# A change to a kernel

A Trainium2 kernel in raw Bass. Each change is traced through the code before it is run; then its result is given, and at the end why.

## The inputs

From the reference program:

~~~python
D_MODEL = 1024
BATCH = 1
SEQ = 1024
DEPTH = 1
PLE_DIM = 256
GDN_HEADS = 4
GDN_HEAD_DIM = 128
GDN_WIDTH = GDN_HEADS * GDN_HEAD_DIM
GDN_CONV = 4
GDN_CHUNK = 64
SB_HEADS = 8
SB_HEAD_DIM = 64
SB_WIDTH = SB_HEADS * SB_HEAD_DIM
SB_BLOCK = 128
D_MIX = GDN_WIDTH + SB_WIDTH
IN_COLS = 4 * GDN_WIDTH + 2 * GDN_HEADS + 3 * SB_WIDTH
N_GROUPS = 8
EXPERTS_PER_GROUP = 8
N_EXPERTS = N_GROUPS * EXPERTS_PER_GROUP
TOP_K = 2
D_EXPERT = D_MODEL // 4
MOE_BLOCK = 128
EPS = 1e-6
kernel_name = 'hybrid_gdn_stickbreak_hmoe_block'
_drawn_inputs = setup_inputs
def setup_inputs(seed: int = 0) -> dict:
    key = jax.random.key(seed)
    ks = jax.random.split(key, 22)
    f32 = jnp.float32
    def normal(k, shape, scale):
        return jax.random.normal(k, shape, f32) * scale
    def gain(k, shape):
        return 1.0 + 0.02 * jax.random.normal(k, shape, f32)
    return {
        'x': normal(ks[0], (BATCH, SEQ, D_MODEL), 1.0),
        'p': normal(ks[1], (DEPTH, BATCH, SEQ, PLE_DIM), 1.0),
        'ln_mix': gain(ks[2], (DEPTH, D_MODEL)),
        'w_in': normal(ks[3], (DEPTH, D_MODEL, IN_COLS), D_MODEL ** -0.5),
        'conv_w': normal(ks[4], (DEPTH, GDN_CONV, 3 * GDN_WIDTH), GDN_CONV ** -0.5),
        'a_log': jnp.log(jax.random.uniform(ks[5], (DEPTH, GDN_HEADS), f32, 1.0, 16.0)),
        'dt_bias': normal(ks[6], (DEPTH, GDN_HEADS), 0.1),
        'gdn_norm_w': gain(ks[7], (DEPTH, GDN_HEAD_DIM)),
        'sb_norm_w': gain(ks[8], (DEPTH, SB_HEAD_DIM)),
        'w_out': normal(ks[9], (DEPTH, D_MIX, D_MODEL), D_MIX ** -0.5),
        'ln_moe': gain(ks[10], (DEPTH, D_MODEL)),
        'w_router_group': normal(ks[11], (DEPTH, D_MODEL, N_GROUPS), D_MODEL ** -0.5),
        'b_router_group': normal(ks[12], (DEPTH, N_GROUPS), 0.01),
        'w_router_expert': normal(ks[13], (DEPTH, D_MODEL, N_EXPERTS), D_MODEL ** -0.5),
        'b_router_expert': normal(ks[14], (DEPTH, N_EXPERTS), 0.01),
        'w_expert_gate': normal(ks[15], (DEPTH, N_EXPERTS, D_MODEL, D_EXPERT), D_MODEL ** -0.5),
        'w_expert_up': normal(ks[16], (DEPTH, N_EXPERTS, D_MODEL, D_EXPERT), D_MODEL ** -0.5),
        'w_expert_down': normal(ks[17], (DEPTH, N_EXPERTS, D_EXPERT, D_MODEL), D_EXPERT ** -0.5),
        'ln_ple': gain(ks[18], (DEPTH, D_MODEL)),
        'w_ple_gate': normal(ks[19], (DEPTH, D_MODEL, D_MODEL), D_MODEL ** -0.5),
        'w_ple_proj': normal(ks[20], (DEPTH, PLE_DIM, D_MODEL), PLE_DIM ** -0.5),
        'ln_final': gain(ks[21], (D_MODEL,)),
    }
def setup_inputs(seed=0):
    import zlib
    import numpy as np
    out = dict(_drawn_inputs(seed))
    spreads = {}
    factors = {'a_log': 5.089,
     'dt_bias': 8.0,
     'gdn_norm_w': 5.471,
     'sb_norm_w': 3.176,
     'ln_moe': 3.077,
     'b_router_group': 6.598,
     'b_router_expert': 6.183,
     'ln_ple': 8.0,
     'ln_final': 2.748}
    for name, (base, spread) in spreads.items():
        noise = np.random.default_rng([zlib.crc32(name.encode()), seed]).standard_normal(out[name].shape)
        drawn = base * np.exp(spread * noise) if base else spread * noise
        out[name] = jnp.asarray(drawn.astype(out[name].dtype))
    for name, factor in factors.items():
        out[name] = (out[name] * factor).astype(out[name].dtype)
    return out
~~~

## The kernel

This version passes the check below. Parts that the changes do not touch are left out, as marked.

~~~python
import numpy as np
import concourse.bass as bass
from concourse import mybir
from contextlib import ExitStack
F32 = mybir.dt.float32
BF16 = mybir.dt.bfloat16
I32 = mybir.dt.int32
U32 = mybir.dt.uint32
ALU = mybir.AluOpType
ACT = mybir.ActivationFunctionType
AX = mybir.AxisListType
ds = bass.ds
P = 128
SEQ, D = 1024, 1024
NT = SEQ // P
KT = D // P
GH, GD, CONV = 4, 128, 4
GW = GH * GD
SH, SD = 8, 64
SW = SH * SD
# ... lines 21 to 25 left out
NQK = 2 * GH
NQKV = 3 * GH
NSQK = 2 * SW // P
# ... lines 29 to 35 stand in the diff
    consts = {
# ... lines 37 to 55 stand in the diff
    NCT = NQKV + NSQK
    NZ = GW + 2 * GH
    ZH = NZ // 2
    rows_v = rows_d.rearrange("(n t h) p -> t n (h p)", n=3, t=NT)
    with ExitStack() as ctx:
        sb = lambda n, s, d=F32: ctx.enter_context(nc.sbuf_tensor(n, s, d))
        pb = lambda n, s, d=F32: ctx.enter_context(nc.psum_tensor(n, s, d))
        sems = []
        def sem(n):
            sems.append(nc.alloc_semaphore(n))
            return sems[-1]
# ... lines 67 to 69 left out
        u_sb = sb("u_sb", [P, 2, CONV - 1 + SEQ])
        cacc = sb("cacc", [P, SEQ])
# ... lines 72 to 86 left out
        g = sb("g_dec", [P, TH])
        dl = sb("dl", [P, TH])
        egc = sb("egc", [P, TH])
        rt = sb("rt", [P, NT, NQK])
# ... lines 91 to 101 stand in the diff
        ps_gate = pb("ps_gate", [P, 512])
        pst = [ps[1][:].rearrange("p (k n) -> p k n", k=KT), psk[:].rearrange("p a (k n) -> p (a k) n", n=P)]
        ps_taps = ps_small[:, 0:CONV * NQKV]
        psn = ps_small[:, 64:64 + NT * NQK].rearrange("p (t c) -> p t c", t=NT)
        p_cum = ps_gate[:, 0:2 * TH].rearrange("p (a i) -> p a i", a=2)
# ... lines 107 to 111 left out
        y_stored = [sem("y_stored_even"), sem("y_stored_odd")]
        ch_done, ch_copied, conv_done, conv_step, silu_done, sqr_done, ssq_done = (sem(n) for n in (
            "ch_done", "ch_copied", "conv_done", "conv_step", "silu_done", "sqr_done", "ssq_done"))
        wz_in, wv_in, ones_done, pad_done, tok_done, tok_read, z_stored = (sem(n) for n in (
            "wz_in", "wv_in", "ones_done", "pad_done", "tok_done", "tok_read", "z_stored"))
        hp_in, upto_in, v_step, a_step, pe_cum, rows_tr, rows_ok, rows_st = (sem(n) for n in (
            "hp_in", "upto_in", "v_step", "a_step", "pe_cum", "rows_tr", "rows_ok", "rows_st"))
# ... lines 119 to 124 stand in the diff
            def _(sp):
                def load_w(ct):
# ... lines 127 to 132 stand in the diff
                        sp.dma_start(ident[:], A["c_ident"]).then_inc(const_in, 16)
                        sp.dma_start(lnw[:], A["ln_mix"][0].rearrange("(p k) -> p k", k=KT)).then_inc(const_in, 16)
# ... lines 135 to 139 left out
                sp.dma_start(hp[:, 0, :], A["a_log"][0:1, :].to_broadcast([P, GH])).then_inc(hp_in, 16)
                sp.dma_start(hp[:, 1, :], A["dt_bias"][0:1, :].to_broadcast([P, GH])).then_inc(hp_in, 16)
                sp.dma_start(upto[:], A["c_upto"]).then_inc(upto_in, 16)
                for ct in range(NCT):
# ... lines 144 to 146 left out
                    if ct == NQK:
                        sp.wait_ge(tok_done, 2 * NT)
                        sp.dma_start(w_tok[:, :, 0:SW], w_v[:, :, C_SV:C_SV + SW]).then_inc(wv_in, 16)
                        sp.wait_ge(tok_read, 2 * NT)
                        sp.dma_start(S["z_d"].rearrange("(t p) n -> p t n", p=P), z_sb).then_inc(z_stored, 16)
                    if ct < NQKV:
                        sp.wait_ge(silu_done, ct + 1)
                        sp.dma_start(qkv_d[ct * P:(ct + 1) * P, :], y_sb[:, ct % 2]).then_inc(y_stored[ct % 2], 16)
                    else:
                        sp.wait_ge(ch_copied, ct + 1)
                        sp.dma_start(sqk_d[(ct - NQKV) * P:(ct - NQKV + 1) * P, :], y_sb[:, ct % 2]).then_inc(y_stored[ct % 2], 16)
                    if ct == NQK + 2:
                        sp.wait_ge(rows_ok, 1)
                        sp.dma_start(rows_d, rows_sb[:]).then_inc(rows_st, 16)
# ... lines 161 to 173 stand in the diff
                def transposes(t):
                    pe.wait_ge(xn_done, t + 1)
# ... lines 176 to 197 left out
                def token_rows(m, t, bank, c0, n):
                    if m >= 2:
                        pe.wait_ge(tok_read, m - 1)
                    for k in range(KT):
# ... lines 202 to 207 stand in the diff
                    transposes(t)
                project(0, 0)
# ... lines 210 to 223 left out
                for ct in range(NQK, NCT):
# ... lines 225 to 231 left out
                    if ct == NQK + 2:
# ... lines 233 to 238 stand in the diff
            @block.scalar
            def _(act):
# ... lines 241 to 247 left out
                def conv_and_silu(ct):
# ... lines 249 to 252 left out
                    act.activation(u_sb[:, s, CONV - 1:], ps[s][:], ACT.Copy).then_inc(ch_copied, 1)
                    act.wait_ge(conv_done, ct + 1)
                    if ct >= 2:
                        act.wait_ge(y_stored[s], 16 * (ct // 2))
                    act.activation(y_sb[:, s], cacc[:], ACT.Silu).then_inc(silu_done, 1)
# ... lines 258 to 263 left out
                for t in range(NT):
                    act.wait_ge(tok_done, 2 * t + 1)
                    act.activation(z_sb[:, t, 0:ZH], psk[:, 0, 0:ZH], ACT.Silu).then_inc(tok_read, 1)
                    act.wait_ge(tok_done, 2 * t + 2)
                    act.activation(z_sb[:, t, ZH:GW], psk[:, 1, 0:GW - ZH], ACT.Silu)
                    act.activation(ba_sb[:, t, :], psk[:, 1, GW - ZH:ZH], ACT.Copy).then_inc(tok_read, 1)
# ... lines 270 to 275 left out
                act.wait_ge(tok_read, 2 * NT)
# ... lines 277 to 280 left out
                conv_and_silu(NQK + 1)
# ... lines 282 to 284 left out
                act.activation(col_last[:], p_cum[:, 1, :], ACT.Exp).then_inc(a_step, 1)
# ... lines 286 to 303 stand in the diff
            @block.vector
            def _(dve):
                dve.memset(ones[:], 1.0).then_inc(ones_done, 1)
                for s in range(2):
                    dve.memset(u_sb[:, s, 0:CONV - 1], 0.0).then_inc(pad_done, 1)
# ... lines 309 to 311 left out
                for t in range(NT + 1):
# ... lines 313 to 317 left out
                    if t >= 1:
                        dve.wait_ge(tr_done, t)
                        dve.tensor_tensor(hT[:, :, (t - 1) * P:t * P], pst[(t - 1) % 2],
                                          lnw[:].unsqueeze(2).to_broadcast([P, KT, P]), ALU.mult).then_inc(hT_done, 1)
                def convolve(ct):
# ... lines 323 to 326 left out
                    dve.tensor_scalar(cacc[:], u_sb[:, s, CONV - 1:], taps[:, CONV - 1, ct:ct + 1], None, ALU.mult).then_inc(conv_step, 1)
                    for i in range(CONV - 1):
                        dve.wait_ge(conv_step, ct * (CONV - 1) + i + 1)
                        dve.scalar_tensor_tensor(cacc[:], u_sb[:, s, i:i + SEQ], taps[:, i, ct:ct + 1], cacc[:],
                                                 ALU.mult, ALU.add).then_inc(conv_step if i < CONV - 2 else conv_done, 1)
# ... lines 332 to 341 left out
                dve.wait_ge(tok_read, 2 * NT)
# ... lines 343 to 346 left out
                dve.wait_ge(ssq_done, NQK)
# ... lines 348 to 371 left out
                convolve(NQK + 2)
# ... lines 373 to 378 stand in the diff
                    row = lambda n: row_b[:, s, n, :].rearrange("p (h i) -> p h i", h=GH)
                    b3 = lambda v: v[:, hs].unsqueeze(2).to_broadcast([P, GH, P])
                    dve.wait_ge(row_in[s], 16 * (c // 2 + 1))
                    if c >= 2:
                        dve.wait_ge(mat_done, c - 1)
                    dve.tensor_tensor(dec[:, s], row(0), b3(cols[:, 0, :]), ALU.subtract).then_inc(diff_step, 1)
# ... lines 385 to 387 left out
                    dve.tensor_tensor(dec[:, s], dec[:, s], b3(r_k), ALU.mult).then_inc(dk_done, 1)
# ... lines 389 to 394 stand in the diff
                pool.wait_ge(nh_done, 1)
                for t in range(NT):
                    pool.wait_ge(ss_done, t + 1)
                    pool.tensor_scalar(rsx[:, t:t + 1], ssx[:, t:t + 1], 1.0 / D, EPS, ALU.mult, ALU.add).then_inc(ms_done, 1)
                    pool.wait_ge(ms_done, t + 1)
                    pool.tensor_tensor(rsx[:, t:t + 1], rsx[:, t:t + 1], neghalf[:], ALU.pow).then_inc(rs_done, 1)
                for c in range(NT):
                    s = c % 2
                    hs = slice(c * GH, (c + 1) * GH)
                    pool.wait_ge(egr_done, c + 1)
                    pool.wait_ge(row_in[s], 16 * (c // 2 + 1))
                    pool.tensor_tensor(row_q[:, hs], egr[:, s], row_b[:, s, 1, :].rearrange("p (h i) -> p h i", h=GH), ALU.mult).then_inc(rq_done, 1)
                    pool.wait_ge(mat_done, c + 1)
# ... lines 408 to 423 stand in the diff
    with ExitStack() as ctx:
        sb = lambda n, s, d=F32: ctx.enter_context(nc.sbuf_tensor(n, s, d))
        pb = lambda n, s, d=F32: ctx.enter_context(nc.psum_tensor(n, s, d))
        sem = lambda n: ctx.enter_context(nc.semaphore(n))
        gst = sb("gst", [P, 2, NQKV, P])
        LT, X, XT, Y = (sb(n, [P, GH, P]) for n in ("LT", "X", "XT", "Y"))
        QKT, vb, kd, qe, R, VN = (sb(n, [P, GH, P]) for n in ("QKT", "vb", "kd", "qe", "Rr", "VN"))
        St, Sg = sb("St", [P, GH, P]), sb("Sg", [P, GH, P])
        GA, GB, GC = (pb(n, [P, GH, P]) for n in ("GA", "GB", "GC"))
# ... lines 433 to 443 left out
        chunk_in = [sem("chunk_in0"), sem("chunk_in1")]
# ... lines 445 to 462 stand in the diff
            with e.Fori(0, NT // 2) as j:
                for s in range(2):
                    body(j, s, 2 * j + s)
        with nc.Block() as block:
            @block.sync
            def _(sp):
# ... lines 469 to 474 stand in the diff
                with sp.Fori(0, NT // 2 - 1) as j:
                    for s in range(2):
                        i = 2 * j + s
                        sp.wait_ge(S_ok, i + 2)
                        sp.wait_ge(log_done, i * NS + NS)
                        sp.sem_inc(passed, 1)
                        sp.wait_ge(qe_ok, i + 1)
                        sp.sem_inc(passed, 1)
                        load(i + 2, s)
            @block.tensor
            def _(pe):
                hd = lambda x, h: x[:, h, :]
                def logits(i, s, j, k):
                    t, c0, c1 = STRIPS[k]
# ... lines 489 to 497 left out
                def transposes(i, k):
                    t, c0, c1 = STRIPS[k]
# ... lines 500 to 504 left out
                def weighted(i, k):
                    t, c0, c1 = STRIPS[k]
# ... lines 507 to 509 left out
                    first = c1 == (t + 1) * P
                    n = (c1 - c0) // P
                    for b in range(n):
                        last = pe.matmul(OB[:, t, :], wT[:, k % 2, b * P:(b + 1) * P], v_sb[:, c0 // P + b, ds(i * SD, SD)],
                                         start=first and b == 0, stop=c0 == 0 and b == n - 1)
# ... lines 515 to 526 stand in the diff
                        last.then_inc(qk_done, 1)
                    elif piece == "vt_kt":
# ... lines 529 to 559 stand in the diff
                            last = pe.matmul(GA[:, h, :], hd(k, h), St[:, h, :], start=True, stop=True)
# ... lines 561 to 567 stand in the diff
                    elif piece == "ods":
                        pe.wait_ge(qe_ok, i + 1)
                        pe.wait_ge(VN_ok, i + 1)
                        for h in range(GH):
                            pe.matmul(GB[:, h, :], qe[:, h, :], St[:, h, :], start=True, stop=False)
                            last = pe.matmul(GB[:, h, :], QKT[:, h, :], VN[:, h, :], start=False, stop=True)
                        last.then_inc(o_done, 1)
                        for h in range(GH):
                            last = pe.matmul(GA[:, h, :], kd[:, h, :], VN[:, h, :], start=True, stop=True)
                        last.then_inc(ds_done, 1)
                pe.wait_ge(setup, 3)
                pe.wait_ge(pool_step, 4)
# ... lines 580 to 585 stand in the diff
                            logits(i, s, j, k)
                        for p in pieces_at(2 * k):
# ... lines 588 to 596 left out
            def _(act):
                flat = lambda x: x[:].rearrange("p h n -> p (h n)")
                def breaks(i, k):
                    t, c0, c1 = STRIPS[k]
# ... lines 601 to 605 left out
                def evacuate(i, k):
                    t, c0, c1 = STRIPS[k]
                    n = c1 - c0
                    act.wait_ge(tr_done, i * NS + (k + 4))
                    act.wait_ge(pv_done, i * NS + (k + 1))
                    act.activation(wT[:, k % 2, 0:n], TB[k % 2][:, 0:n], ACT.Copy).then_inc(ev_done, 1)
                def delta(piece, i):
# ... lines 613 to 621 stand in the diff
                    elif piece == "ods":
                        act.wait_ge(o_done, i + 1)
                        act.activation(mx[:, ds(i, 1), 0:GW].rearrange("p a n -> p (a n)"), flat(GB), ACT.Copy).then_inc(O_ok, 1)
                act.sem_inc(sig_done, 2)
                act.sem_inc(ev_done, 2)
                act.sem_inc(at_done, 1)
                act.sem_inc(O_ok, 1)
                def body(j, s, i):
# ... lines 630 to 639 left out
                    act.activation(mx[:, :, ds(i * SD + GW, SD)], OB[:], ACT.Copy).then_inc(at_done, 1)
                both(body, act)
            @block.vector
            def _(dve):
                dve.memset(St[:], 0.0).then_inc(setup, 1)
                for n in range(2):
                    dve.memset(Pm[:, n, SEQ:SEQ + 1], 1.0).then_inc(setup, 1)
                dve.wait_ge(setup, 3)
                dve.sem_inc(S_ok, 1)
                dve.wait_ge(mask_in, 16)
                def scan(i, k):
                    t, c0, c1 = STRIPS[k]
# ... lines 652 to 654 left out
                    if t >= 4 and c0 == 0:
                        dve.wait_ge(scan_done, i * NS + k)
                    out = Pm[:, t % 2, o + c0:o + c1]
                    dve.tensor_tensor_scan(out[:, ::-1], rem[:, k % 2, 0:n][:, ::-1], rem[:, k % 2, 0:n][:, ::-1],
                                           Pm[:, t % 2, o + c1:o + c1 + 1], ALU.mult, ALU.bypass).then_inc(scan_done, 1)
# ... lines 660 to 668 stand in the diff
                        dve.wait_ge(vt_done, i + 1)
# ... lines 670 to 693 stand in the diff
                        dve.wait_ge(ks_done, i + 1)
                        for h in range(GH):
                            last = dve.scalar_tensor_tensor(R[:, h, :], GA[:, h, :], coef[:, ds(i * GH + h, 1)], vb[:, h, :], ALU.mult, ALU.add)
                        last.then_inc(R_ok, 1)
                    elif piece == "ods":
                        dve.wait_ge(ds_done, i + 2)
                        dve.wait_ge(Sg_ok, i + 1)
                        dve.tensor_tensor(St[:], Sg[:], GA[:], ALU.add).then_inc(S_ok, 1)
# ... lines 702 to 708 left out
                            delta(p, j, s, i)
                both(body, dve)
# ... lines 711 to 716 stand in the diff
                pool.affine_select(out=negb[:], in_=negb[:], compare_op=ALU.is_gt, fill=-1e30, base=0,
                                   pattern=[[-1, P]], channel_multiplier=1).then_inc(pool_step, 1)
                pool.affine_select(out=identb[:], in_=identb[:], compare_op=ALU.not_equal, fill=1.0, base=0,
                                   pattern=[[-1, P]], channel_multiplier=1).then_inc(pool_step, 1)
                pool.wait_ge(pool_step, 4)
                def weights(i, k):
                    t, c0, c1 = STRIPS[k]
                    n = c1 - c0
                    o = SEQ - (t + 1) * P
                    pool.wait_ge(scan_done, i * NS + (k + 1))
                    pool.wait_ge(tr_done, i * NS + (k + 1))
                    pool.tensor_tensor(wt[:, k % 3, 0:n], brk[:, k % 2, 0:n], Pm[:, t % 2, o + c0 + 1:o + c1 + 1],
                                       ALU.mult).then_inc(w_done, 1)
# ... lines 730 to 740 stand in the diff
                        weights(i, k)
# ... lines 742 to 750 left out
def stage_output_projection(nc, A, S):
    ident, mx, lg_sb = (S[n] for n in ("ident", "mx", "lg_sb"))
# ... lines 753 to 756 left out
    with ExitStack() as ctx:
        sb = lambda n, s, d=F32: ctx.enter_context(nc.sbuf_tensor(n, s, d))
        pb = lambda n, s, d=F32: ctx.enter_context(nc.psum_tensor(n, s, d))
        sem = lambda n: ctx.enter_context(nc.semaphore(n))
# ... lines 761 to 786 left out
        passed = sem("o_passed")
        h_out = [sem("h_out0"), sem("h_out1")]
        with nc.Block() as block:
            @block.sync
            def _(sp):
                def load_rows(t, s):
                    sp.dma_start(x_sb[:, s], x_v[:, ds(t, 1), :].rearrange("p a d -> p (a d)")).then_inc(x_in[s], 16)
                    sp.dma_start(z_sb[:, s], z_v[:, ds(t, 1), :].rearrange("p a n -> p (a n)")).then_inc(z_in[s], 16)
# ... lines 795 to 981 left out
def stage_route(nc, A, S):
    lg, gates, onehot, rank, npass = (S[n] for n in ("lg_sb", "gates", "onehot", "rank", "npass"))
    with ExitStack() as ctx:
        sb = lambda n, s, d=F32: ctx.enter_context(nc.sbuf_tensor(n, s, d))
        pb = lambda n, s, d=F32: ctx.enter_context(nc.psum_tensor(n, s, d))
        sem = lambda n: ctx.enter_context(nc.semaphore(n))
        small = lambda n: sb(n, [P, NT, NG])
        one = lambda n: sb(n, [P, NT])
# ... lines 990 to 996 left out
        before = sb("before", [P, P], BF16)
# ... lines 998 to 1002 left out
        with nc.Block() as block:
            @block.gpsimd
            def _(pool):
# ... lines 1006 to 1010 left out
                pool.affine_select(out=before[:], in_=before[:], compare_op=ALU.is_gt, fill=0.0, base=0,
                                   pattern=[[1, P]], channel_multiplier=-1).then_inc(g_ok, 1)
# ... lines 1013 to 1088 left out
def stage_experts(nc, A, S):
    onehot, rank, npass, ident = S["onehot"], S["rank"], S["npass"], S["ident"]
    h_d, y_d, w_gu, gu_in = S["h_d"], S["y_d"], S["w_gu"], S["gu_in"]
# ... lines 1092 to 1094 left out
    with ExitStack() as ctx:
        sb = lambda n, s, d=F32: ctx.enter_context(nc.sbuf_tensor(n, s, d))
        pb = lambda n, s, d=F32: ctx.enter_context(nc.psum_tensor(n, s, d))
        sem = lambda n: ctx.enter_context(nc.semaphore(n))
# ... lines 1099 to 1111 left out
        hs = sb("hs", [P, DE])
# ... lines 1113 to 1124 left out
        passed = sem("e_passed")
        hot_ok, tab_pe, tab_step, tab_ok = sem("hot_ok"), sem("tab_pe"), sem("tab_step"), sem("tab_ok")
        xt_done, xT_ok, gu_done, sg_ok, hs_ok, ht_done, hT_ok, y_done, ys_ok = (sem(n) for n in (
# ... lines 1128 to 1351 left out
def stage_per_layer_embedding(nc, A, S):
    ident, x_sb, gates, w_g = (S[n] for n in ("ident", "mx", "gates", "w_g"))
# ... lines 1354 to 1357 left out
    with ExitStack() as ctx:
        sb = lambda n, s, d=F32: ctx.enter_context(nc.sbuf_tensor(n, s, d))
        pb = lambda n, s, d=F32: ctx.enter_context(nc.psum_tensor(n, s, d))
        sem = lambda n: ctx.enter_context(nc.semaphore(n))
# ... lines 1362 to 1377 left out
        passed = sem("f_passed")
# ... lines 1379 to 1381 left out
        x2_step, x2_ok, s2_ok, r2_step, r2_ok, xn_ok, xt_done, xT_ok = (sem(n) for n in (
# ... lines 1383 to 1386 left out
        with nc.Block() as block:
# ... lines 1388 to 1497 left out
            def _(pe):
                def transposes(t, s, first, nth):
# ... lines 1500 to 1510 left out
                    last.then_inc(xt_done, 1)
# ... lines 1512 to 1536 left out
                transposes(0, 0, True, 0)
                tiles_skewed(pe, step)
# ... lines 1539 to 1545 stand in the diff
        keep(whole, "ident", [P, P])
        keep(whole, "mx", [P, NT, D])
        with ExitStack() as mixing:
            keep(mixing, "v_sb", [P, NT, SW])
            for name in ("decay_qk", "decay_kk", "row_q"):
                keep(mixing, name, [P, TH, P])
# ... lines 1552 to 1559 stand in the diff
        S["w_g"] = S["w_gu"][:, 0].rearrange("p (k n) -> p k n", k=KT)
        S["gu_in"] = [whole.enter_context(nc.semaphore(f"gu_in{s}")) for s in range(2)]
        keep(whole, "lnp", [P, KT])
        with ExitStack() as moe:
            keep(moe, "onehot", [P, 2, NT, NE])
# ... lines 1565 to 1575 left out
    arrays, A = {}, {}
# ... lines 1577 to 1579 left out
        A[name] = nc.dram_tensor(f"in_{name}", a.shape, mybir.dt.from_np(a.dtype), kind="ExternalInput").ap()
# ... lines 1581 to 1584 left out
~~~

## The check

Each version is built for the chip and then run in the instruction-level simulator with its race detector on. The run must end, and the outputs must be finite and agree with the reference within bounds. A version can fail by a data race, a semaphore race, a deadlock, NaN or inf, wrong values, a read of memory that it has not written, or a refusal by the build. The simulator fills memory that was never written with NaN and refuses most reads of bytes that still belong to an earlier tile.

## Change 1, to the kernel above

~~~diff
--- before.py
+++ after.py
@@ -29,7 +29,8 @@
 TH = NT * GH
 NG, EPG, NE, DE, PLE = 8, 8, 64, 256, 256
 EPS = 1e-6
-LEVELS = 7
+BS = 32
+NBLK = P // BS
 def shape_constants():
     i = np.arange(P)
     row, col = i[:, None], i[None, :]
@@ -37,19 +38,16 @@
         "c_ident": np.eye(P, dtype=np.float32),
         "c_upto": (row <= col).astype(np.float32),
     }
-    masks = np.zeros((P, LEVELS, 2, P), np.int32)
-    for n in range(LEVELS):
-        s = 1 << n
-        m = ((row // s) == (col // s) + 1) & ((row // s) % 2 == 1)
-        masks[:, n, 0] = m
-        masks[:, n, 1] = m.T
-    consts["c_masks"] = masks
+    below = lambda s: ((row // s) == (col // s) + 1) & ((row // s) % 2 == 1)
+    consts["c_blocks"] = ((row // BS) == (col // BS)).astype(np.float32)
+    consts["c_masks"] = np.stack([below(BS), below(2 * BS).T], 1).astype(np.int32)
     return consts
 def stage_front(nc, A, S):
     x, w_in = A["x"], A["w_in"][0]
     x_tok = x[0].rearrange("(t p) d -> p t d", p=P)
     w_v = w_in.rearrange("(p k) c -> p k c", k=KT)
-    qkv_d, sqk_d, rows_d = S["qkv_d"], S["sqk_d"], S["rows_d"]
+    qkv_d, sqk_d, rows_d, lb_d, xb_d = S["qkv_d"], S["sqk_d"], S["rows_d"], S["lb_d"], S["xb_d"]
+    x_diag = S["x_diag"]
     ident, v_sb, mx = S["ident"], S["v_sb"], S["mx"]
     decay_qk, decay_kk, row_q = S["decay_qk"], S["decay_kk"], S["row_q"]
     beta, col_kd, col_last, coef = S["beta"], S["col_kd"], S["col_last"], S["coef"]
@@ -91,11 +89,16 @@
         r_k = sb("r_k", [P, TH])
         cols = sb("cols", [P, 3, TH])
         rows_sb = sb("rows_sb", [3 * TH, P])
+        kst = sb("kst", [P, 2, GH, P])
         x_sb = mx
         z_sb = mx[:, 0:NT // 2, :].rearrange("p a (b n) -> p (a b) n", b=2)
         xn = [row_b[:, s].rearrange("p n m -> p (n m)")[:, 0:D] for s in range(2)]
         dec = sq_sb[:, 0].rearrange("p (s h i) -> p s h i", s=2, h=GH)
         egr = sq_sb[:, 1].rearrange("p (s h i) -> p s h i", s=2, h=GH)
+        l_blk = cacc[:].rearrange("p (j i) -> p j i", j=BS)
+        x_blk = u_sb[:, 0, 0:BS * BS].rearrange("p (i c) -> p i c", i=BS)
+        outer = u_sb[:, 1, 0:BS * BS]
+        k_v = qkv_d[GW:2 * GW].rearrange("(h p) t -> p h t", p=P)
         ps = [pb("ps0", [P, SEQ]), pb("ps1", [P, SEQ])]
         psk = pb("psk", [P, 2, 512])
         ps_small = pb("ps_small", [P, 512])
@@ -119,6 +122,9 @@
         row_in = [sem("row_in0"), sem("row_in1")]
         egr_done, diff_step, diff_done, exp_done, dk_done, mat_done, rq_done = (sem(n) for n in (
             "egr_done", "diff_step", "diff_done", "exp_done", "dk_done", "mat_done", "rq_done"))
+        k_in = [sem("k_in0"), sem("k_in1")]
+        sel_done, kk_done, lt_done, lb_st, lb_in, inv_step, inv_done, xb_st, xd_in = (sem(n) for n in (
+            "sel_done", "kk_done", "lt_done", "lb_st", "lb_in", "inv_step", "inv_done", "xb_st", "xd_in"))
         column = lambda ct: ct * P if ct < NQKV else C_SQ + (ct - NQKV) * P
         with nc.Block() as block:
             @block.sync
@@ -127,6 +133,13 @@
                     sp.dma_start(w_ct[:, ct % 2], w_v[:, :, column(ct):column(ct) + P]).then_inc(w_in_sem[ct % 2], 16)
                 def load_rows(c):
                     sp.dma_start(row_b[:, c % 2], rows_v[c].unsqueeze(0).to_broadcast([P, 3, GH * P])).then_inc(row_in[c % 2], 16)
+                def load_k(c):
+                    sp.dma_start(kst[:, c % 2], k_v[:, :, c * P:(c + 1) * P]).then_inc(k_in[c % 2], 16)
+                def store_blocks(c0, c1):
+                    for b in range(NBLK):
+                        d = slice(b * BS, (b + 1) * BS)
+                        sp.dma_start(lb_d[c0 * GH:c1 * GH, b].rearrange("n j i -> j n i"),
+                                     decay_kk[d, c0 * GH:c1 * GH, d]).then_inc(lb_st, 16)
                 for t in range(NT):
                     sp.dma_start(x_sb[:, t, :], x_tok[:, t, :]).then_inc(x_in[t], 16)
                     if t == 0:
@@ -161,13 +174,35 @@
                         sp.wait_ge(rows_st, 16)
                         load_rows(0)
                         load_rows(1)
-                    if NQKV <= ct < NQKV + NT - 2:
-                        c = ct - NQKV
-                        sp.wait_ge(mat_done, c + 1)
-                        sp.wait_ge(rq_done, c + 1)
-                        load_rows(c + 2)
+                        for s in range(2):
+                            sp.wait_ge(y_stored[s], 16 * (NQK // 2))
+                        load_k(0)
+                        load_k(1)
+                    if NQKV <= ct < NQKV + NT // 2:
+                        for c in (2 * (ct - NQKV), 2 * (ct - NQKV) + 1):
+                            if c + 2 < NT:
+                                sp.wait_ge(mat_done, c + 1)
+                                sp.wait_ge(rq_done, c + 1)
+                                load_rows(c + 2)
+                                sp.wait_ge(kk_done, c + 1)
+                                load_k(c + 2)
+                    if ct == NQKV + 3:
+                        sp.wait_ge(lt_done, NT // 2)
+                        store_blocks(0, NT // 2)
+                    if ct == NQKV + 4:
+                        sp.wait_ge(lt_done, NT)
+                        store_blocks(NT // 2, NT)
+                    if ct == NQKV + 5:
+                        sp.wait_ge(lb_st, 16 * 2 * NBLK)
+                        sp.dma_start(l_blk, lb_d.rearrange("n b j i -> (n b) j i")).then_inc(lb_in, 16)
+                sp.wait_ge(inv_done, 1)
+                sp.dma_start(xb_d.rearrange("n b i c -> (n b) i c"), x_blk).then_inc(xb_st, 16)
+                sp.wait_ge(xb_st, 16)
+                for b in range(NBLK):
+                    sp.dma_start(x_diag[b * BS:(b + 1) * BS], xb_d[:, b].rearrange("n i c -> i n c")).then_inc(xd_in, 16)
                 for s in range(2):
                     sp.wait_ge(y_stored[s], 16 * (NCT // 2))
+                sp.wait_ge(xd_in, 16 * NBLK)
                 sp.wait_ge(z_stored, 16)
             @block.tensor
             def _(pe):
@@ -202,6 +237,13 @@
                         last = pe.matmul(psk[:, bank, 0:n], hT[:, k, t * P:(t + 1) * P], w_tok[:, k, c0:c0 + n],
                                          start=k == 0, stop=k == KT - 1)
                     last.then_inc(tok_done, 1)
+                def gram(c):
+                    pe.wait_ge(k_in[c % 2], 16 * (c // 2 + 1))
+                    if c >= 2:
+                        pe.wait_ge(lt_done, c - 1)
+                    for h in range(GH):
+                        last = pe.matmul(psk[:, c % 2, h * P:(h + 1) * P], kst[:, c % 2, h, :], kst[:, c % 2, h, :], start=True, stop=True)
+                    last.then_inc(kk_done, 1)
                 pe.wait_ge(const_in, 48)
                 pe.transpose(ps_taps, taps_in[:], ident[0:CONV * NQKV, 0:CONV * NQKV]).then_inc(taps_tr, 1)
                 for t in range(NT // 2):
@@ -233,6 +275,12 @@
                         pe.wait_ge(v_step, 16)
                         pe.wait_ge(a_step, 7)
                         pe.transpose(p_rows, cols[:].rearrange("p n i -> p (n i)"), ident[:]).then_inc(rows_tr, 1)
+                    if ct == NQKV:
+                        pe.wait_ge(tok_read, 2 * NT)
+                    if NQKV <= ct < NQKV + NT // 2:
+                        gram(2 * (ct - NQKV))
+                        gram(2 * (ct - NQKV) + 1)
+                pe.wait_ge(lt_done, NT)
                 pe.wait_ge(wv_in, 16)
                 for t in range(NT):
                     token_rows(2 * NT + t, t, t % 2, 0, SW)
@@ -286,18 +334,22 @@
                 act.activation(egc[:], cols[:, 0, :], ACT.Exp).then_inc(a_step, 1)
                 conv_and_silu(NQK + 2)
                 conv_and_silu(NQK + 3)
-                for c in range(NSQK):
-                    ct = NQKV + c
+                def copy_channels(ct):
                     s = ct % 2
                     act.wait_ge(ch_done, ct + 1)
                     act.wait_ge(y_stored[s], 16 * (ct // 2))
                     act.activation(y_sb[:, s], ps[s][:], ACT.Copy).then_inc(ch_copied, 1)
+                for c in range(NT):
+                    if c % 2 == 0:
+                        copy_channels(NQKV + c // 2)
                     act.wait_ge(row_in[c % 2], 16 * (c // 2 + 1))
                     if c >= 2:
                         act.wait_ge(rq_done, c - 1)
                     act.activation(egr[:, c % 2].rearrange("p h i -> p (h i)"), row_b[:, c % 2, 0, :], ACT.Exp).then_inc(egr_done, 1)
                     act.wait_ge(diff_done, c + 1)
                     act.activation(dec[:, c % 2], dec[:, c % 2], ACT.Exp).then_inc(exp_done, 1)
+                for ct in range(NQKV + NT // 2, NCT):
+                    copy_channels(ct)
                 for t in range(NT):
                     act.wait_ge(tok_done, 2 * NT + t + 1)
                     act.activation(v_sb[:, t, :], psk[:, t % 2, :], ACT.Copy).then_inc(tok_read, 1)
@@ -373,6 +425,12 @@
                 dve.wait_ge(rows_tr, 1)
                 dve.tensor_copy(rows_sb[:], p_rows).then_inc(rows_ok, 1)
                 convolve(NQK + 3)
+                def triangle(c):
+                    hs = slice(c * GH, (c + 1) * GH)
+                    dve.wait_ge(kk_done, c + 1)
+                    dve.wait_ge(sel_done, c + 1)
+                    dve.tensor_tensor(decay_kk[:, hs].rearrange("p h i -> p (h i)"), decay_kk[:, hs].rearrange("p h i -> p (h i)"),
+                                      psk[:, c % 2, :], ALU.mult).then_inc(lt_done, 1)
                 for c in range(NT):
                     s = c % 2
                     hs = slice(c * GH, (c + 1) * GH)
@@ -389,6 +447,23 @@
                     dve.wait_ge(dk_done, c + 1)
                     dve.tensor_tensor(decay_qk[:, hs], dec[:, s], row(1), ALU.mult)
                     dve.tensor_tensor(decay_kk[:, hs], dec[:, s], row(2), ALU.mult).then_inc(mat_done, 1)
+                    if c >= 2:
+                        triangle(c - 2)
+                triangle(NT - 2)
+                triangle(NT - 1)
+                dve.memset(u_sb[:, 0, 0:BS * BS], 0.0).then_inc(inv_step, 1)
+                dve.wait_ge(inv_step, 1)
+                dve.memset(u_sb[:, 0, 0:BS * BS:BS + 1], 1.0).then_inc(inv_step, 1)
+                dve.wait_ge(lb_in, 16)
+                for j in range(BS - 1):
+                    m, n = BS - 1 - j, j + 1
+                    o = outer[:, 0:m * n].rearrange("p (i c) -> p i c", i=m)
+                    dve.wait_ge(inv_step, 2 + 2 * j)
+                    dve.tensor_tensor(o, l_blk[:, j, j + 1:].unsqueeze(2).to_broadcast([P, m, n]),
+                                      x_blk[:, j, 0:n].unsqueeze(1).to_broadcast([P, m, n]), ALU.mult).then_inc(inv_step, 1)
+                    dve.wait_ge(inv_step, 3 + 2 * j)
+                    dve.tensor_tensor(x_blk[:, j + 1:, 0:n], x_blk[:, j + 1:, 0:n], o, ALU.add).then_inc(
+                        inv_step if j < BS - 2 else inv_done, 1)
             @block.gpsimd
             def _(pool):
                 pool.memset(neghalf[:], -0.5).then_inc(nh_done, 1)
@@ -408,16 +483,16 @@
                     pool.affine_select(out=decay_qk[:, hs], in_=decay_qk[:, hs], compare_op=ALU.is_ge, fill=0.0, base=0,
                                        pattern=[[0, GH], [1, P]], channel_multiplier=-1)
                     pool.affine_select(out=decay_kk[:, hs], in_=decay_kk[:, hs], compare_op=ALU.is_gt, fill=0.0, base=0,
-                                       pattern=[[0, GH], [1, P]], channel_multiplier=-1)
+                                       pattern=[[0, GH], [1, P]], channel_multiplier=-1).then_inc(sel_done, 1)
         nc.clear_and_free_semaphores(sems)
         nc.all_engine_barrier()
 STRIPS = [(t, c0, min(c0 + 512, (t + 1) * P)) for t in range(NT) for c0 in ((512, 0) if t >= 4 else (0,))]
 NS = len(STRIPS)
 def stage_mixers(nc, A, S):
-    ident, masks = S["ident"], S["masks"]
+    ident, masks, dmask = S["ident"], S["masks"], S["dmask"]
     decay_qk, decay_kk, row_q = S["decay_qk"], S["decay_kk"], S["row_q"]
     beta, col_kd, col_last, coef = S["beta"], S["col_kd"], S["col_last"], S["coef"]
-    v_sb, mx = S["v_sb"], S["mx"]
+    v_sb, mx, x_diag = S["v_sb"], S["mx"], S["x_diag"]
     qkv_v = S["qkv_d"].rearrange("(n p) t -> p n t", p=P)
     sqk_v = S["sqk_d"].rearrange("(a h p) t -> p a h t", a=2, p=SD)
     assert SH == NT
@@ -445,18 +520,19 @@
         head_in = [sem("head_in0"), sem("head_in1")]
         setup = sem("m_setup")
         mask_in = sem("mask_in")
+        dmask_in = sem("dmask_in")
         passed = sem("passed")
         pool_step = sem("pool_step")
-        kk_done, qk_done, vt_done, kt_done, lt_done = (sem(n) for n in ("kk_done", "qk_done", "vt_done", "kt_done", "lt_done"))
+        qk_done, vt_done, kt_done, xt_done, XT_ok = (sem(n) for n in ("qk_done", "vt_done", "kt_done", "xt_done", "XT_ok"))
         y_done, z_done, ks_done, vn_done, o_done, ds_done = (sem(n) for n in ("y_done", "z_done", "ks_done", "vn_done", "o_done", "ds_done"))
-        LT_ok, QKT_ok, vb_ok, kd_ok, X_ok, R_ok, Sg_ok, S_ok = (sem(n) for n in (
-            "LT_ok", "QKT_ok", "vb_ok", "kd_ok", "X_ok", "R_ok", "Sg_ok", "S_ok"))
+        QKT_ok, vb_ok, kd_ok, X_ok, R_ok, Sg_ok, S_ok = (sem(n) for n in (
+            "QKT_ok", "vb_ok", "kd_ok", "X_ok", "R_ok", "Sg_ok", "S_ok"))
         Y_ok, VN_ok, O_ok, init_ok, qe_ok = (sem(n) for n in ("Y_ok", "VN_ok", "O_ok", "init_ok", "qe_ok"))
         log_done, sig_done, scan_done, w_done, tr_done, ev_done, pv_done, at_done = (sem(n) for n in (
             "log_done", "sig_done", "scan_done", "w_done", "wtr_done", "ev_done", "pv_done", "at_done"))
         STEPS = NS + 3
-        LV = LEVELS - 1
-        pieces = ["kk_qk", "vt_kt", "lt"] + [f"{a}{n}" for n in range(1, LEVELS) for a in "yz"] + ["ks", "vn", "ods"]
+        LV = 2
+        pieces = ["y1", "qk", "z1", "vt_kt", "y2", "z2", "ks", "vn", "ods"]
         def pieces_at(pos):
             return [p for n, p in enumerate(pieces) if n * (2 * STEPS) // len(pieces) == pos]
         def both(body, e):
@@ -469,6 +545,7 @@
                 def load(i, s):
                     sp.dma_start(gst[:, s], qkv_v[:, :, ds(i * P, P)]).then_inc(chunk_in[s], 16)
                     sp.dma_start(qk_st[:, s], sqk_v[:, :, ds(i, 1), :].rearrange("p a h t -> p a (h t)")).then_inc(head_in[s], 16)
+                sp.dma_start(dmask[:], A["c_blocks"]).then_inc(dmask_in, 16)
                 sp.dma_start(masks[:], A["c_masks"]).then_inc(mask_in, 16)
                 load(0, 0)
                 load(1, 1)
@@ -515,12 +592,8 @@
                     last.then_inc(pv_done, 1)
                 def delta(piece, j, s, i):
                     q, k, v = gst[:, s, 0:GH], gst[:, s, GH:2 * GH], gst[:, s, 2 * GH:3 * GH]
-                    if piece == "kk_qk":
+                    if piece == "qk":
                         pe.wait_ge(chunk_in[s], j * 16 + 16)
-                        pe.wait_ge(S_ok, i + 1)
-                        for h in range(GH):
-                            last = pe.matmul(GA[:, h, :], hd(k, h), hd(k, h), start=True, stop=True)
-                        last.then_inc(kk_done, 1)
                         pe.wait_ge(O_ok, i + 1)
                         for h in range(GH):
                             last = pe.matmul(GB[:, h, :], hd(k, h), hd(q, h), start=True, stop=True)
@@ -529,31 +602,35 @@
                         for h in range(GH):
                             last = pe.transpose(GC[:, h, :], hd(v, h), ident[:])
                         last.then_inc(vt_done, 1)
-                        pe.wait_ge(LT_ok, i + 1)
                         for h in range(GH):
                             last = pe.transpose(GA[:, h, :], hd(k, h), ident[:])
                         last.then_inc(kt_done, 1)
-                    elif piece == "lt":
-                        pe.wait_ge(QKT_ok, i + 1)
-                        for h in range(GH):
-                            last = pe.transpose(GB[:, h, :], LT[:, h, :], ident[:])
-                        last.then_inc(lt_done, 1)
-                        pe.wait_ge(vb_ok, i + 1)
-                        pe.wait_ge(kd_ok, i + 1)
                     elif piece[0] == "y":
                         n = int(piece[1])
-                        pe.wait_ge(X_ok, i * LEVELS + n)
+                        if n == 1:
+                            pe.wait_ge(S_ok, i + 1)
+                            pe.wait_ge(init_ok, i + 1)
+                        else:
+                            pe.wait_ge(vb_ok, i + 1)
+                            pe.wait_ge(kd_ok, i + 1)
+                            pe.wait_ge(X_ok, i * LV + 1)
                         for h in range(GH):
                             last = pe.matmul(GA[:, h, :], LT[:, h, :], X[:, h, :], start=True, stop=True)
                         last.then_inc(y_done, 1)
+                        for h in range(GH):
+                            last = pe.transpose(GC[:, h, :], X[:, h, :], ident[:])
+                        last.then_inc(xt_done, 1)
                     elif piece[0] == "z":
                         n = int(piece[1])
                         pe.wait_ge(Y_ok, i * LV + n)
-                        if n < LV:
-                            for h in range(GH):
-                                pe.matmul(GB[:, h, :], XT[:, h, :], Y[:, h, :], start=True, stop=True)
+                        pe.wait_ge(XT_ok, i * LV + n)
+                        if n == 1:
+                            pe.wait_ge(QKT_ok, i + 1)
                         for h in range(GH):
-                            last = pe.matmul(GC[:, h, :], Y[:, h, :], XT[:, h, :], start=True, stop=True)
+                            if n == 1:
+                                last = pe.matmul(GB[:, h, :], XT[:, h, :], Y[:, h, :], start=True, stop=True)
+                            else:
+                                last = pe.matmul(GC[:, h, :], Y[:, h, :], XT[:, h, :], start=True, stop=True)
                         last.then_inc(z_done, 1)
                     elif piece == "ks":
                         for h in range(GH):
@@ -561,7 +638,7 @@
                         last.then_inc(ks_done, 1)
                     elif piece == "vn":
                         pe.wait_ge(R_ok, i + 1)
-                        pe.wait_ge(X_ok, (i + 1) * LEVELS)
+                        pe.wait_ge(X_ok, (i + 1) * LV)
                         for h in range(GH):
                             last = pe.matmul(GC[:, h, :], XT[:, h, :], R[:, h, :], start=True, stop=True)
                         last.then_inc(vn_done, 1)
@@ -580,6 +657,7 @@
                 pe.sem_inc(tr_done, 3)
                 pe.sem_inc(pv_done, 2)
                 pe.sem_inc(ds_done, 1)
+                pe.sem_inc(xt_done, 1)
                 def body(j, s, i):
                     for k in range(STEPS):
                         if k < NS:
@@ -613,9 +691,9 @@
                     if piece[0] == "y":
                         n = int(piece[1])
                         act.wait_ge(y_done, i * LV + n)
-                        if n == 1:
-                            act.wait_ge(ds_done, i + 1)
                         act.activation(flat(Y), flat(GA), ACT.Copy).then_inc(Y_ok, 1)
+                        act.wait_ge(xt_done, i * LV + n + 1)
+                        act.activation(flat(XT), flat(GC), ACT.Copy).then_inc(XT_ok, 1)
                     elif piece == "vn":
                         act.wait_ge(vn_done, i + 1)
                         act.activation(flat(VN), flat(GC), ACT.Copy).then_inc(VN_ok, 1)
@@ -660,9 +738,7 @@
                 def delta(piece, j, s, i):
                     b3 = lambda x: x.rearrange("p t h -> p (t h)").unsqueeze(2).to_broadcast([P, GH, P])
                     hs = ds(i * GH, GH)
-                    if piece == "kk_qk":
-                        dve.wait_ge(kk_done, i + 1)
-                        dve.tensor_tensor(LT[:], GA[:], decay_kk[:, hs, :], ALU.mult).then_inc(LT_ok, 1)
+                    if piece == "qk":
                         dve.wait_ge(qk_done, i + 1)
                         dve.tensor_tensor(QKT[:], GB[:], decay_qk[:, hs, :], ALU.mult).then_inc(QKT_ok, 1)
                     elif piece == "vt_kt":
@@ -670,24 +746,13 @@
                         dve.tensor_tensor(vb[:], GC[:], b3(beta[:, ds(i, 1), :]), ALU.mult).then_inc(vb_ok, 1)
                         dve.wait_ge(kt_done, i + 1)
                         dve.tensor_tensor(kd[:], GA[:], col_kd[:, hs].unsqueeze(2).to_broadcast([P, GH, P]), ALU.mult).then_inc(kd_ok, 1)
-                    elif piece == "lt":
-                        m = lambda n, tr: masks[:, n, tr, :].unsqueeze(1).to_broadcast([P, GH, P])
-                        dve.wait_ge(init_ok, i + 1)
-                        dve.wait_ge(lt_done, i + 1)
-                        dve.sem_inc(passed, 1)
-                        dve.copy_predicated(X[:], m(0, 0), GB[:])
-                        dve.wait_ge(LT_ok, i + 1)
-                        dve.sem_inc(passed, 1)
-                        dve.copy_predicated(XT[:], m(0, 1), LT[:]).then_inc(X_ok, 1)
                     elif piece[0] == "z":
                         n = int(piece[1])
-                        m = lambda tr: masks[:, n, tr, :].unsqueeze(1).to_broadcast([P, GH, P])
                         dve.wait_ge(z_done, i * LV + n)
-                        dve.wait_ge(X_ok, i * LEVELS + n)
+                        dve.wait_ge(XT_ok, i * LV + n)
                         dve.sem_inc(passed, 1)
-                        if n < LV:
-                            dve.copy_predicated(X[:], m(0), GB[:])
-                        dve.copy_predicated(XT[:], m(1), GC[:]).then_inc(X_ok, 1)
+                        to, of = (X, GB) if n == 1 else (XT, GC)
+                        dve.copy_predicated(to[:], masks[:, n - 1, :].unsqueeze(1).to_broadcast([P, GH, P]), of[:]).then_inc(X_ok, 1)
                     elif piece == "ks":
                         dve.wait_ge(S_ok, i + 1)
                         dve.tensor_tensor(Sg[:], St[:], col_last[:, hs].unsqueeze(2).to_broadcast([P, GH, P]), ALU.mult).then_inc(Sg_ok, 1)
@@ -711,6 +776,7 @@
             @block.gpsimd
             def _(pool):
                 pool.sem_inc(w_done, 2)
+                pool.wait_ge(dmask_in, 16)
                 pool.memset(negb[:], 0.0).then_inc(pool_step, 1)
                 pool.memset(identb[:], 0.0).then_inc(pool_step, 1)
                 pool.wait_ge(pool_step, 2)
@@ -730,11 +796,12 @@
                 def body(j, s, i):
                     for k in range(NS):
                         if k == 1:
+                            pool.wait_ge(xt_done, i * LV + 1)
+                            blk = lambda x: x.rearrange("p h (b c) -> p h b c", b=NBLK)
+                            pool.tensor_tensor(blk(X[:]), x_diag[:, ds(i * GH, GH), :].unsqueeze(2).to_broadcast([P, GH, NBLK, BS]),
+                                               blk(dmask[:].unsqueeze(1).to_broadcast([P, GH, P])), ALU.mult)
+                            pool.tensor_copy(LT[:], decay_kk[:, ds(i * GH, GH), :]).then_inc(init_ok, 1)
                             pool.wait_ge(ds_done, i + 1)
-                            ib = ident[:].unsqueeze(1).to_broadcast([P, GH, P])
-                            pool.sem_inc(passed, 1)
-                            pool.tensor_copy(X[:], ib)
-                            pool.tensor_copy(XT[:], ib).then_inc(init_ok, 1)
                             pool.wait_ge(chunk_in[s], j * 16 + 16)
                             hs = ds(i * GH, GH)
                             pool.tensor_tensor(qe[:], gst[:, s, 0:GH], row_q[:, hs, :], ALU.mult).then_inc(qe_ok, 1)
@@ -1539,7 +1606,8 @@
 def build_program(nc, A):
     dram = lambda n, s: nc.dram_tensor(n, s, F32, kind="Internal").ap()
     S = {"qkv_d": dram("qkv_d", [3 * GW, SEQ]), "sqk_d": dram("sqk_d", [2 * SW, SEQ]), "z_d": dram("z_d", [SEQ, GW]),
-         "rows_d": dram("rows_d", [3 * TH, P]), "h_d": dram("h_d", [SEQ, D]), "y_d": dram("y_d", [2 * SEQ, D])}
+         "rows_d": dram("rows_d", [3 * TH, P]),
+         "lb_d": dram("lb_d", [TH, NBLK, BS, BS]), "xb_d": dram("xb_d", [TH, NBLK, BS, BS]), "h_d": dram("h_d", [SEQ, D]), "y_d": dram("y_d", [2 * SEQ, D])}
     with ExitStack() as whole:
         def keep(stack, name, shape, dtype=F32):
             S[name] = stack.enter_context(nc.sbuf_tensor(name, shape, dtype))
@@ -1552,8 +1620,10 @@
             keep(mixing, "beta", [P, NT, GH])
             for name in ("col_kd", "col_last", "coef"):
                 keep(mixing, name, [P, TH])
+            keep(mixing, "x_diag", [P, TH, BS])
             stage_front(nc, A, S)
-            keep(mixing, "masks", [P, LEVELS, 2, P], I32)
+            keep(mixing, "masks", [P, 2, P], I32)
+            keep(mixing, "dmask", [P, P])
             stage_mixers(nc, A, S)
         keep(whole, "gates", [P, 2, NT])
         keep(whole, "w_gu", [P, 2, KT * D])
~~~

### Trace

1. Hunks in order.
- Constants: `LEVELS` becomes `BS = 32`, `NBLK = 4`; `c_masks` shrinks to [P, 2, P]; `c_blocks` is new.
- Front buffers: `kst`, `x_diag`; `l_blk` over `cacc`, `x_blk` and `outer` over `u_sb`; DRAM `lb_d`, `xb_d`; new semaphores.
- Front SP: k loads, paired row loads, block stores, one load, final scatter.
- Front PE: `gram` into `psk`. ACT: channel copies regrouped. DVE: `triangle` and block inversion. Pool: `sel_done`.
- Mixers: levels reduced to two, `XT` made by a transpose through `GC`, `LT` and `X` written by Pool, pieces reordered.
- Build: two DRAM tensors, `x_diag`, smaller `masks`, `dmask`.

2. Is the block algebra right? `LT[j,i]` is L[i,j], and the level step adds X L X, so X = I + L X. Store: `decay_kk[d, n, d]` is [32,16,32], matching `"n j i -> j n i"`. `l_blk` has (n b) = 32*4 = 128 partitions. Step j adds `l_blk[:, j, i] * x_blk[:, j, c]` for i>j, c<=j: forward substitution. For j=0, m=31, n=1; j=15, m=16, n=16 (256 elements, inside 1024); j=30, m=1, n=31. The diagonal memset, stride 33, touches 32 elements, the last 1023. Correct.

3. Do the `inv_step` counts fit? The memsets give 1, 2. At j=0, wait 2, product gives 3, wait 3, add gives 4; j=1 waits 4; j=30 waits 62 and 63, and its add raises `inv_done`. Each same-engine dependence has its wait.

4. Are the reused buffers free? The `l_blk` load overwrites `cacc`, last read by the Silu of ct=11. SP passed `sp.wait_ge(silu_done, ct + 1)` at 12. `u_sb` is last read by `convolve(11)`; ACT waits on `conv_done`, later raises `exp_done`, and DVE waits on that before `mat_done`. Closed.

5. DRAM ordering. `load_k(0)` needs k rows, ct 4..7. The waits are `y_stored[s]` >= 64. Could the store of ct=8 supply part of that? `silu(8)` itself waits for 64, and its store follows `silu_done`, so the first four stores of the slot had landed. `lb_d` is read after 128 = 8 DMAs of 16, all that were issued. `xb_d` is read after `xb_st` 16. `x_diag` is complete at `xd_in` 64, awaited before the block ends.

6. Gram banks and waits. `psk` was read by ACT; PE waits on `tok_read` 16. `gram(2)` waits on `lt_done` 1 and `k_in[0]` 32. `load_k(2)` waits on `kk_done` 1. `triangle(c)` waits on `kk_done` and `sel_done` at c+1; neighbouring grams use the other bank. The later value projection waits on `lt_done` 8. This meets the Trainium skill's PSUM page, which forbids two engines in one bank and quadrant together.

7. Cycle in the front? SP at ct=12 needs `mat_done` 1, `rq_done` 1, `kk_done` 1, then 2. None needs `lt_done`. At ct=13 PE's `gram(2)` needs `triangle(0)`, which follows DVE chunk 2. Chunk 2 needs rows loaded at SP ct=12 and ACT c=2, behind `copy_channels(13)`. That needs PE's projection 13. Its placement relative to the added block is left out, but the block stands at the loop's end. For c=4 the copy is 14, with slot 0 stores through 12 issued. At ct=15, `gram(7)` needs `load_k(7)`, issued at SP ct=14. Of SP's own DMAs, its `lt_done` 4 and 8 waits need only ones already issued. No cycle is printed.

8. Mixer algebra. y1 gives Y = L X and X transposed; z1 gives X Y into `GB`, copied to `X` under the 32-wide lower mask. y2 repeats; z2 gives (X Y) transposed into `GC`, copied to `XT` under the transposed 64-wide mask. `vn` uses `XT`. Two levels take 32 to 128. `X` starts as `x_diag` spread over four blocks times `dmask`, zero off the diagonal blocks.

9. Mixer PSUM. `GA`: y1 waits on `S_ok`; k transposes follow `Y_ok`; y2 waits on `kd_ok`; ks follows `Y_ok` in z2. `GB`: qk waits on `O_ok`, z1 on `QKT_ok`, ods follows X_ok in `vn`. `GC`: y1 follows `VN_ok`; v transposes follow `XT_ok`; y2 waits on `vb_ok`; z2 on `XT_ok`; `vn` on `X_ok` (i+1)*2. Closed.

10. Mixer SBUF and seeds. `xt_done` is seeded 1. Pool at i=0 waits for 1, at i=1 for 3, so both transposes of chunk 0, and the y2 matmuls before them, are done before `X` and `LT` are overwritten. ACT waits 2 for n=1, 3 for n=2. ACT's first `XT` write in a chunk follows its own `vn_done` wait; the second follows z1 in PE order. The Trainium skill's TensorE page states that matmuls complete in program order. `Y`'s removed `ds_done` wait is replaced through PE's `S_ok` wait and `y_done`. `init_ok` on Pool's second instruction also covers the first, since each core runs in order.

11. Can y1 at position 0 deadlock? The nine pieces fall at 0, 3, 6, 10, 13, 16, 20, 23, 26. PE issues `logits(i, 0)` first, then waits on `init_ok`. Pool raises that after `weights(i, 0)`, which needs scan 0, hence ACT's breaks 0. ACT's `y1` waits on `y_done`, so ACT must issue breaks 0 before its piece. Those body lines of ACT and DVE are left out; PE's printed order, strip before piece, is the shape they would need. `tr_done` for `weights(i,0)` is covered by the seed 3. No printed line closes a cycle, though this is the thinnest place.

12. Operands. `x_diag` broadcast needs three free dims, `dmask` two after merging; Pool touches SBUF only. DVE input pairs start at partition 0. `dmask_in` is waited on by Pool, `mask_in` by DVE. SBUF DMA sides put partitions in dim 0.

13. Space. The front grows by `kst` 4096 and `x_diag` 4096. Persistent: 512 + 32768 + 16384 + 49152 + 512 + 4096 = 103424. Visible front sizes: `u_sb` 8216, `cacc` 4096, `kst` 4096. Other shapes implied by use: weights 8192, `hT` 32768, `w_tok` 16640, `row_b` 12288, `sq_sb` and `y_sb` 8192 each, about 102680 together. That is about 206104, before small tensors of a few KiB, against about 208 KiB. The declarations are left out, so the total is not exact; it seems to fit narrowly. The mixers lose 1536 bytes.

14. Weighing: no printed line yields a race, a wrong value or an unwritten read. Remaining risks are the front's SBUF margin and the hidden position of ACT's breaks. The riskiest new access is Pool's overwrite of `X` and `LT`, closed by `pool.wait_ge(xt_done, i * LV + 1)`. The forecast is a pass.

Verdict before the run: it passes the check (chance of passing: 77 in 100).

### Result

The version passed the check. It also gave the right result on a Trainium2 chip.

## Why change 1 passed

A near version failed with a data race:

~~~text
RaceCondition: Serialization hazard (Pool instruction with Q7 core 2 writing SBUF partitions 32-47 then Pool instruction with Q7 core 0 writing SBUF partitions 32-47): the earlier instruction is Pool instruction #52 and engine Pool is only synchronized with Pool instructions through #51 when the current instruction issues; two Q7 cores both reading, or both writing, the same 16 SBUF partitions at the same time can corrupt data and hang the Pool engine (seen on trn2 hardware). Make the Pool engine wait for the earlier instruction's completion before it issues the current one.
Earlier instruction:
[cut]
~~~

From that version to this one (the hunks that bear on the fault; 5 others are left out):

~~~diff
--- before.py
+++ after.py
@@ -774,4 +777,5 @@
             def _(pool):
                 pool.sem_inc(w_done, 2)
+                pool.wait_ge(dmask_in, 16)
                 pool.memset(negb[:], 0.0).then_inc(pool_step, 1)
                 pool.memset(identb[:], 0.0).then_inc(pool_step, 1)
@@ -781,6 +785,5 @@
                 pool.affine_select(out=identb[:], in_=identb[:], compare_op=ALU.not_equal, fill=1.0, base=0,
                                    pattern=[[-1, P]], channel_multiplier=1).then_inc(pool_step, 1)
-                pool.memset(X[:], 0.0).then_inc(pool_step, 1)
-                pool.wait_ge(pool_step, 5)
+                pool.wait_ge(pool_step, 4)
                 def weights(i, k):
                     t, c0, c1 = STRIPS[k]
@@ -795,9 +798,7 @@
                         if k == 1:
                             pool.wait_ge(xt_done, i * LV + 1)
-                            for b in range(NBLK):
-                                d = slice(b * BS, (b + 1) * BS)
-                                if b % 2:
-                                    pool.memset(X[d, :, (b - 1) * BS:b * BS], 0.0)
-                                pool.tensor_copy(X[d, :, d], x_diag[d, ds(i * GH, GH), :])
+                            blk = lambda x: x.rearrange("p h (b c) -> p h b c", b=NBLK)
+                            pool.tensor_tensor(blk(X[:]), x_diag[:, ds(i * GH, GH), :].unsqueeze(2).to_broadcast([P, GH, NBLK, BS]),
+                                               blk(dmask[:].unsqueeze(1).to_broadcast([P, GH, P])), ALU.mult)
                             pool.tensor_copy(LT[:], decay_kk[:, ds(i * GH, GH), :]).then_inc(init_ok, 1)
                             pool.wait_ge(ds_done, i + 1)
~~~

The easiest place to break is the rebuilding of `X` on Pool. The message states the rule: two Q7 cores writing the same 16 partitions need a completion wait between the two instructions. Cores are counted from the operand's start partition.

The near version looped over `d = slice(b * BS, (b + 1) * BS)`. At b = 1, `pool.memset(X[d, :, (b - 1) * BS:b * BS], 0.0)` starts at partition 32, so core 0 writes 32-47. Core 2 writes 32-47 only in an instruction that starts at 0 and spans at least 48 partitions. The message does not name the pair. Likely #52 is the `pool.tensor_tensor(wt[:, k % 3, 0:n], ...)` of k = 0, full width and not waited for. The b = 0 copy covers only 32 partitions, so it cannot be that one.

The passing version writes `X` with one `pool.tensor_tensor(blk(X[:]), ...)` from partition 0. The printed Pool compute instructions of this stage all start there, so each core keeps its own 16 partitions. The zeros outside the diagonal blocks come from `dmask`, loaded before `pool.wait_ge(dmask_in, 16)` passes, and the product fills all of `X` each chunk. Reuse is held by `pool.wait_ge(xt_done, i * LV + 1)`: 1, then 3. The simulator and chip runs both passed.

The trace in hindsight. Step 10 carried the forecast: it closed Pool's overwrite of `X` and `LT` with the `xt_done` count, and the recount agrees (seed 1, two more per chunk). The gap is that steps 10 and 12 never ask where Pool operands start. "since each core runs in order" holds for both writes; that both start at partition 0 is left unstated. The recounts also agree for the inversion (waits 62 and 63 at j = 30), the piece positions, and 206104 bytes. Steps 7, 11 and 13 leaned partly on left-out lines. The pass settles that the front fits and that neither stage hangs in the runs made.

To carry over. When a change makes Pool write per-block partition slices, count the Q7 cores from each operand's start partition, and look for an unwaited Pool instruction with another start that puts a different core on the same 16 partitions.
